# A change to a kernel

A Trainium2 kernel in raw Bass. Each change is traced through the code before it is run; then its result is given, and at the end why.

## The inputs

From the reference program:

~~~python
D_MODEL = 1024
BATCH = 1
SEQ = 512
DEPTH = 1
CHUNK = 64
CONV_CH = 512
CONV_WIDTH = 31
N_HEADS = 8
HEAD_DIM = 64
N_KV = 2
ATTN_W = N_HEADS * HEAD_DIM
IDX_HEADS = 8
IDX_DIM = 32
TOPK_MAX = 256
Q_BLOCK = 128
REL_BUCKETS = 32
REL_MAX_DIST = 128
N_GROUPS = 4
EXPERTS_PER_GROUP = 8
N_EXPERTS = N_GROUPS * EXPERTS_PER_GROUP
EXPERT_FF = 256
TOP_IN_GROUP = 2
EPS = 1e-6
SPLITS = (2 * CONV_CH, ATTN_W, N_KV * HEAD_DIM, N_KV * HEAD_DIM,
          IDX_HEADS * IDX_DIM, IDX_DIM, IDX_HEADS, D_MODEL, D_MODEL)
IN_COLS = 2 * CONV_CH + ATTN_W + 2 * N_KV * HEAD_DIM + IDX_HEADS * IDX_DIM + IDX_DIM + IDX_HEADS + 2 * D_MODEL
kernel_name = "hybrid_conv_dsa_hmoe_block"
_drawn_inputs = setup_inputs
def setup_inputs(seed: int = 0) -> dict:
    key = jax.random.key(seed)
    ks = jax.random.split(key, 24)
    nrm = lambda k, shape, scale: jax.random.normal(k, shape, jnp.float32) * scale
    D = D_MODEL
    return {
        "x": nrm(ks[0], (BATCH, SEQ, D), 1.0),
        "g_mix": 1.0 + nrm(ks[1], (DEPTH, D), 0.01),
        "w_in": nrm(ks[2], (DEPTH, D, IN_COLS), D ** -0.5),
        "conv_w": nrm(ks[3], (DEPTH, CONV_WIDTH, CONV_CH), CONV_WIDTH ** -0.5),
        "conv_b": nrm(ks[4], (DEPTH, CONV_CH), 0.01),
        "conv_ln_g": 1.0 + nrm(ks[5], (DEPTH, CONV_CH), 0.01),
        "conv_ln_b": nrm(ks[6], (DEPTH, CONV_CH), 0.01),
        "w_conv_out": nrm(ks[7], (DEPTH, CONV_CH, D), CONV_CH ** -0.5),
        "w_attn_out": nrm(ks[8], (DEPTH, ATTN_W, D), ATTN_W ** -0.5),
        "w_out": nrm(ks[9], (DEPTH, D, D), D ** -0.5),
        "rel_bias": nrm(ks[10], (REL_BUCKETS, N_HEADS), 0.5),
        "g_ffn": 1.0 + nrm(ks[11], (DEPTH, D), 0.01),
        "w_group_router": nrm(ks[12], (DEPTH, D, N_GROUPS), D ** -0.5),
        "b_group_router": nrm(ks[13], (DEPTH, N_GROUPS), 0.01),
        "w_expert_router": nrm(ks[14], (DEPTH, N_GROUPS, D, EXPERTS_PER_GROUP), D ** -0.5),
        "b_expert_router": nrm(ks[15], (DEPTH, N_GROUPS, EXPERTS_PER_GROUP), 0.01),
        "w_e_gate": nrm(ks[16], (DEPTH, N_EXPERTS, D, EXPERT_FF), D ** -0.5),
        "w_e_up": nrm(ks[17], (DEPTH, N_EXPERTS, D, EXPERT_FF), D ** -0.5),
        "w_e_down": nrm(ks[18], (DEPTH, N_EXPERTS, EXPERT_FF, D), EXPERT_FF ** -0.5),
        "g_final": 1.0 + nrm(ks[19], (D,), 0.01),
    }
def setup_inputs(seed=0):
    import zlib
    import numpy as np
    out = dict(_drawn_inputs(seed))
    spreads = {}
    factors = {'conv_ln_g': 16.42,
     'conv_ln_b': 15.753,
     'b_group_router': 23.119,
     'b_expert_router': 15.564,
     'g_final': 32.144,
     'g_mix': 3.13,
     'conv_b': 2.685,
     'g_ffn': 5.189}
    for name, (base, spread) in spreads.items():
        noise = np.random.default_rng([zlib.crc32(name.encode()), seed]).standard_normal(out[name].shape)
        drawn = base * np.exp(spread * noise) if base else spread * noise
        out[name] = __import__('jax').numpy.asarray(drawn.astype(out[name].dtype))
    for name, factor in factors.items():
        out[name] = (out[name] * factor).astype(out[name].dtype)
    return out
~~~

## The kernel

This version passes the check below. Parts that the changes do not touch are left out, as marked.

~~~python
from contextlib import ExitStack
import numpy as np
import concourse.bass as bass
from concourse import mybir
F32 = mybir.dt.float32
BF16 = mybir.dt.bfloat16
F32R = mybir.dt.float32r
I32 = mybir.dt.int32
U32 = mybir.dt.uint32
ALU = mybir.AluOpType
ACT = mybir.ActivationFunctionType
AX = mybir.AxisListType.X
P = 128
BANK = 512
NEG = -3.0e38
MASKED = -1.0e30
EPS = 1e-6
CHUNK = 64
HEAD_DIM = 64
TOPK = 128
BIG_ROW = 4096
BUCKET_STARTS = [0, 1, 2, 3, 4, 5, 6, 7, 8, 12, 16, 23, 32, 46, 64, 91]
def bucket_runs(lowest, highest):
    ends = [s - 1 for s in BUCKET_STARTS[1:]] + [1 << 20]
    runs = []
    for k in range(15, -1, -1):
        runs.append((-ends[k], -max(BUCKET_STARTS[k], 1), 16 + k))
    for k in range(16):
        runs.append((BUCKET_STARTS[k], ends[k], k))
    clipped = [(max(a, lowest), min(b, highest), k) for a, b, k in runs]
    return [(a, b, k) for a, b, k in clipped if a <= b]
def descending(ap):
    (part, (step, n)) = ap.ap
    return bass.AP(ap.tensor, ap.offset + step * (n - 1), [part, [-step, n]])
def spread(ap, axis, n):
    shape = list(ap.shape)
    shape.insert(axis, n)
    return ap.unsqueeze(axis).to_broadcast(shape)
def build(nc, x, g_mix, w_in, conv_w, conv_b, conv_ln_g, conv_ln_b, w_conv_out, w_attn_out, w_out,
          rel_bias, g_ffn, w_gr, b_gr, w_er, b_er, w_e_gate, w_e_up, w_e_down, g_final, out):
    _, T, D = x.shape
    TB = T // P
    KD = D // P
    C = conv_w.shape[2]
    CC = C // P
    TAPS = conv_w.shape[1]
    PAD = TAPS - 1
    POOL_TAPS = 18
    H = rel_bias.shape[1]
    NG, EG = w_er.shape[1], w_er.shape[3]
    NE = NG * EG
    FF = w_e_gate.shape[3]
    SLOTS = 32
    PAIRS = NE // 2
    RING = 4
    SETS = 3
    MAXT = 48
    assert PAIRS + (2 * T - PAIRS) // SLOTS < MAXT
    IH, ID = 8, 32
    LW = NG + NE
# ... lines 61 to 63 left out
    NSMALL = ID + IH
    h2_dram = nc.dram_tensor("h2_rows", (T, D), F32).ap()
    y_dram = nc.dram_tensor("expert_rows", (2 * T, D), F32).ap()
    h2_halves = h2_dram.rearrange("t (u n) -> (t u) n", u=2)
    y_halves = y_dram.rearrange("t (u n) -> (t u) n", u=2)
    bias_dram = nc.dram_tensor("bias_by_distance", (H, 640), F32).ap()
    with ExitStack() as ctx:
        def sb(name, shape, dt=F32):
            return ctx.enter_context(nc.sbuf_tensor(name, shape, dt))
        def sem(name):
            return ctx.enter_context(nc.semaphore(name))
        bank = [ctx.enter_context(nc.psum_tensor(f"bank{i}", [P, BANK], F32)) for i in range(8)]
        REG = 2 * 3 * 2048
# ... lines 77 to 94 left out
        def part(name, shape, at_):
            return nc.alloc_sbuf_tensor_at(name, shape, F32R, offset=at_).ap()
# ... lines 97 to 133 left out
        MOFF = [0, 128, 384, 768]
# ... lines 135 to 139 left out
        before = sb("before", [P, P], BF16)
# ... lines 141 to 168 left out
        def piece(words):
            cut[0] += words
            return gluf[:, cut[0] - words:cut[0]]
# ... lines 172 to 240 left out
        names = """consts_ready ss_done var_ready rstd_ready h_ready cv_mm cv_ev xt_mm hhi_ready hlo_ready
            g_ready w_hi w_lo unit_mm unit_ev index_lo glu_done conv_step vt_mm vt_ev ix_mm ix_relu ix_acc
            mask_ready conv_ready ln_mm yc_ready sq_ready lnvar_ready lnstd_ready diag_ready z_ready silu_ready s_hi s_lo
            qk_mm lg_done nm_ready ex_done ri_ready p_ready pt_mm pt_ev pv_mm ot_ev o_hi o_lo gate_ready branch_ev
            merged m_hi m_lo wo_mm wo_ev h2_ready x2_mm x2_ev wr_ready
            rt_mm exp_in exp_out m_ready rank_mm oh_ready tab_mm tab_ready gu_half gu_mm silu_g hid_ready
            hidT_mm hidT_ev y_mm yev_a xg_mm xtev_a xtev_v idx_copy y_add diagw_ready col_ready late_ready place_mm place_ev late_mm late_add o_ready dve_chain pool_chain
            ys_free rows_ready xg_ready sidx_copy conv_pool order_ready""".split()
        S = {n: sem(n) for n in names}
# ... lines 250 to 253 left out
        NPROJ = 1 + 2 * len(pair_col)
        AO0, CO0, WO0 = NPROJ, NPROJ + KD, NPROJ + 2 * KD
        WO1 = WO0 + KD // 2
        NUNIT = WO0 + KD
        FREE0 = 20
        def unit_raw(u):
            if u == 0:
                return wsm
            if u < AO0:
                q = (u - 1) % 2
                return win[(u - 1) // 2 % 2][:, :, q * P:(q + 1) * P]
            if u < WO0:
                n = (u - AO0) % KD
                return (wao if u < CO0 else wco)[:, :, n * P:(n + 1) * P]
            hf, kp = divmod(u - WO0, 4)
            return wout[hf][:, 2 * kp:2 * kp + 2, :]
        def unit_part(u, part_):
            raw = unit_raw(u)
            k, n = raw.shape[1], raw.shape[2]
            if u >= WO1:
                q, r = divmod(u - WO1, 2)
                return (o_part, s_part)[q][:, r, 2 * part_:2 * part_ + 2, :]
            return w_part[:, u % 2, part_, 0:k * n].rearrange("p (k n) -> p k n", k=k)
        def pair_at(s):
            return (s % NG) * (EG // 2) + s // NG
        place_rank = list(range(SETS)) + [SETS + r for r in (5, 0, 6, 7, 1, 8, 9, 2, 10, 3, 11, 4, 12)]
        assert sorted(place_rank) == list(range(PAIRS))
        def x2_T(turn):
            t = turn % 7
            return bm[:, t, :] if t < 4 else kT[:, t - 4, :] if t < 6 else xg
# ... lines 284 to 286 left out
        def branch_bank(u):
            return bank[(2, 3, 4, 0)[(u - AO0) % 4]]
        def wo_bank(hf, b):
            return (2, 3, 4, 0)[b] if hf else (6, 7, 1, 5)[b]
        late_turns = [(b, n) for b in range(TB) for n in range(2)]
        late_banks = (3, 4, 0, 1, 5, 6, 7, 2)
        def y_row(b, c):
            return yrow[:, 2 * ((b + 2) % TB) + c, :]
        w_in2 = w_in[0].rearrange("(p k) n -> p k n", k=KD)
        @block.sync
        def _(sp):
# ... lines 298 to 332 left out
            wo_in = w_out[0].rearrange("(k p) n -> p k n", p=P)
            for hf, before_ in ((0, CO0), (1, WO0)):
                sp.wait_ge(S["w_lo"], before_)
                sp.dma_start(wout[hf], wo_in[:, :, hf * BANK:(hf + 1) * BANK]).then_inc(ld_wout[hf], 16)
            sp.wait_ge(S["o_lo"], CC)
            sp.dma_start(g_ffn_bc, g_ffn.to_broadcast([P, D])).then_inc(ld_gbc, 16)
            def load_expert(slot, pair, e, half):
                rows = slice(half * (D // 2), (half + 1) * (D // 2))
                for m, w in enumerate((w_e_gate, w_e_up)):
                    sp.dma_start(w_gu[slot][:, e, m, half, :, :],
                                 w[0, bass.ds(pair * 2 + e, 1), rows, :].rearrange("a (p k) f -> p (a k) f", k=KD // 2))\
                        .then_inc(ld_gu[slot], 16)
            def load_half(slot, pair, half):
                for e in range(2):
                    load_expert(slot, pair, e, half)
            def load_down(slot, pair):
                for e in range(2):
                    sp.dma_start(w_dn[slot][:, e, :, :],
                                 w_e_down[0, bass.ds(pair * 2 + e, 1)].rearrange("a (j p) n -> p (a j) n", j=2))\
                        .then_inc(ld_dn[slot], 16)
# ... lines 353 to 407 left out
            def link(ins):
                done[0] += 1
                ins.then_inc(S["pool_chain"], 1)
                pool.wait_ge(S["pool_chain"], done[0])
# ... lines 412 to 443 left out
            def split_lo(u):
                pool.wait_ge(S["w_hi"], u + 1)
                g.tensor_tensor(unit_part(u, 1), unit_raw(u), unit_part(u, 0).bitcast(F32), ALU.subtract)\
                    .then_inc(S["w_lo"], 1)
            def conv_tap(j):
                c = CC - 1
                if j:
                    pool.wait_ge(S["conv_pool"], j)
                    link(g.tensor_scalar(bm[:, 1, :], glu[:, c, j:j + T], cv[:, c, j:j + 1], None, ALU.mult))
                    ins = g.tensor_tensor(yv[:, c, :], bm[:, 1, :], yv[:, c, :], ALU.add)
                else:
                    pool.wait_ge(S["glu_done"], CC)
                    pool.wait_ge(S["cv_ev"], 1)
                    ins = g.tensor_scalar(yv[:, c, :], glu[:, c, 0:T], cv[:, c, 0:1], cv[:, c, TAPS:TAPS + 1],
                                          ALU.mult, ALU.add)
                ins.then_inc(S["conv_pool"], 1)
# ... lines 460 to 487 left out
            def hold(n, free=None):
                ins = g.tensor_tensor(carrier[:, n:n + 1], mhalf[:], mhalf[:], ALU.add)
                if free is not None:
                    ins.then_inc(free, 1)
# ... lines 492 to 495 left out
            def gather(t, u):
                g.tensor_copy(gi1[:, u:u + 1], gidx[:, bass.ds(t, 1)] if not isinstance(t, int) else gidx[:, t:t + 1])\
                    .then_inc(S["idx_copy"], 1)
                pool.wait_ge(S["idx_copy"], t)
                hold(0)
                g.indirect_dma_start(out=ring[:, u, :], out_offset=None, in_=h2_halves,
                                     in_offset=bass.IndirectOffsetOnAxis(ap=gi1[:, u:u + 1], axis=0),
                                     bounds_check=last_token, oob_is_err=False).then_inc(gathered[u], 16)
# ... lines 504 to 547 left out
        def _(pe):
# ... lines 549 to 569 left out
            def products(out_, a_parts, b_parts, start, stop):
                turns = ((0, 0), (0, 1), (1, 0))
                for x_, (p, q) in enumerate(turns):
                    last = mm(out_, a_parts[p], b_parts[q], start=start and x_ == 0, stop=stop and x_ == 2)
                return last
            def k_steps(u, ks):
                w = [unit_part(u, p) for p in range(2)]
                for k in ks:
                    if k == 0:
                        pe.wait_ge(S["w_lo"], u + 1)
                        if u >= 2:
                            pe.wait_ge(S["unit_ev"], u - 1)
                        if u in (2, 3, 4):
                            pe.wait_ge(S["index_lo"], u - 1)
                    last = products(bank[u % 2][0:w[0].shape[2], :], [w[0][:, k, :], w[1][:, k, :]],
                                    [h_hi[:, k, :], h_lo[:, k, :]], k == 0, k == KD - 1)
                    if k == KD - 1:
                        last.then_inc(S["unit_mm"], 1)
            def project(u):
                k_steps(u, range(KD))
            def index_products(group):
                b, hb = 1 + group // 2, group % 2
                n = P * (b + 1)
                for i in range(4):
                    turn = 4 * group + i
                    if turn >= 4:
                        pe.wait_ge(S["ix_relu"], turn - 3)
                    rows = slice(32 * i, 32 * i + 32)
                    products(bank[2 + i][:, 0:n], [qi_part[rows, p, hb, b * P:(b + 1) * P] for p in range(2)],
                             [ki_part[rows, p, 0:n] for p in range(2)], True, True).then_inc(S["ix_mm"], 1)
            for u in range(4):
                project(u)
            for b in range(TB):
                last = tr(bank[7][:, b * IH:(b + 1) * IH], wiT[:, b * P:(b + 1) * P], ident[0:IH, 0:IH])
            last.then_inc(S["vt_mm"], 1)
            pe.wait_ge(S["index_lo"], 3)
            index_products(0)
            project(4)
            index_products(1)
            project(5)
            pe.wait_ge(ld_rows, 64)
            pe.wait_ge(S["vt_ev"], 1)
            for c in range(CC):
                last = tr(bank[7][:, c * (TAPS + 3):(c + 1) * (TAPS + 3)], cvrow[:, c * P:(c + 1) * P],
                          ident[0:TAPS + 3, 0:TAPS + 3])
            last.then_inc(S["cv_mm"], 1)
            pe.wait_ge(S["unit_ev"], 5)
            for b in range(TB):
                last = tr(bank[6][:, b * P:(b + 1) * P], vT[:, b * P:(b + 1) * P], ident[:])
            last.then_inc(S["vt_mm"], 1)
            for group, units in ((2, (6,)), (3, (7, 8)), (4, (9,)), (5, range(10, FREE0 - 1))):
                index_products(group)
                for u in units:
                    project(u)
            def logits(i, heads):
                b, gr = attn[i]
                n = P * (b + 1)
                if i == 0:
                    pe.wait_ge(S["consts_ready"], 2)
                elif b:
                    pe.wait_ge(S["mask_ready"], b)
                for r in heads:
                    if r == 0 and i:
                        pe.wait_ge(S["lg_done"], 4 * i)
                    if r == 3:
                        pe.wait_ge(S["lg_done"], 4 * i + 1)
                    mm(bank[2 + r % 3][:, 0:n], ident_b[:], mask_b[:, MOFF[b]:MOFF[b] + n], start=True, stop=False)
                for r in heads:
                    h = 4 * gr + r
                    lo = HEAD_DIM * (h % 2)
                    mm(bank[2 + r % 3][:, 0:n], qT[lo:lo + HEAD_DIM, h // 2, b * P:(b + 1) * P],
                       kT[lo:lo + HEAD_DIM, gr, 0:n], start=False, stop=True).then_inc(S["qk_mm"], 1)
            pe.wait_ge(S["ix_relu"], 24)
            pe.wait_ge(S["vt_ev"], 2)
            steps = [FREE0 * KD]
            def fill(n):
                end = min(steps[0] + n, NPROJ * KD)
                while steps[0] < end:
                    u, k = divmod(steps[0], KD)
                    upto = min(KD, k + end - steps[0])
                    k_steps(u, range(k, upto))
                    steps[0] += upto - k
            def transpose_probs(i, s):
                pe.wait_ge(S["p_ready"], i + 1)
                pe.wait_ge(S["pt_ev"], tiles_before[i] + s)
                for r in range(4):
                    last = tr(bank[6][:, r * P:(r + 1) * P], prob[i % 2][:, r, s * P:(s + 1) * P], ident[:])
                last.then_inc(S["pt_mm"], 1)
            def heads_out(i):
                b, gr = attn[i]
                pe.wait_ge(S["pt_ev"], tiles_before[i + 1])
                if i:
                    pe.wait_ge(S["ot_ev"], i)
                for s in range(b + 1):
                    for par in range(2):
                        lo = HEAD_DIM * par
                        last = mm(bank[7][lo:lo + HEAD_DIM, 0:2 * P],
                                  vrow[:, s, gr * HEAD_DIM:(gr + 1) * HEAD_DIM], pT[:, s, par::2, :],
                                  start=(s == 0), stop=(s == b))
                last.then_inc(S["pv_mm"], 1)
            logits(0, (0, 1, 2))
            project(FREE0 - 1)
            fill(2)
            logits(0, (3,))
            fill(14)
            steps_at = ((6, 3, 0), (3, 3, 0), (3, 3, 0), (4, 2, 1), (3, 2, 0), (0, 3, 0), (3, 3, 6), (5, 1, 0))
            for i, (b, gr) in enumerate(attn):
                if i + 1 < len(attn):
                    logits(i + 1, (0, 1, 2))
                fill(steps_at[i][0])
                if i + 1 < len(attn):
                    logits(i + 1, (3,))
                for s in range(b + 1):
                    transpose_probs(i, s)
                    fill(steps_at[i][1])
                heads_out(i)
                fill(steps_at[i][2])
            fill(NPROJ * KD)
            def channel_mean():
                pe.wait_ge(S["conv_ready"], 1)
                pe.wait_ge(S["conv_pool"], POOL_TAPS)
                for c in range(CC):
                    last = mm(bank[6][:], ones[:], yv[:, c, :], start=(c == 0), stop=(c == CC - 1))
                last.then_inc(S["ln_mm"], 1)
            def channel_variance():
                pe.wait_ge(S["sq_ready"], CC)
                for b in range(TB):
                    for c in range(CC):
                        last = mm(bank[7][:, b:b + 1], sT[:, c, b * P:(b + 1) * P], ones[:, 0:1],
                                  start=(c == 0), stop=(c == CC - 1))
                last.then_inc(S["ln_mm"], 1)
            def spread_rstd():
                pe.wait_ge(S["diag_ready"], 1)
                mm(bank[7][:], ones[:], score, start=True, stop=True).then_inc(S["ln_mm"], 1)
            pe.wait_ge(S["lg_done"], 4 * len(attn))
            def branch_out(u, parts):
                pe.wait_ge(S["w_lo"], u + 1)
                turn = u - AO0
                if turn >= 4:
                    pe.wait_ge(S["branch_ev"], turn - 3)
                if turn == 3:
                    pe.wait_ge(S["unit_ev"], NPROJ)
                w = [unit_part(u, p) for p in range(2)]
                for c in range(CC):
                    last = products(branch_bank(u)[:], [w[0][:, c, :], w[1][:, c, :]],
                                    [parts[:, 0, c, :], parts[:, 1, c, :]], c == 0, c == CC - 1)
                last.then_inc(S["unit_mm"], 1)
            pe.wait_ge(S["o_lo"], CC)
            channel_mean()
            for u in range(AO0, CO0):
                branch_out(u, o_part)
                if u == AO0 + 1:
                    channel_variance()
                if u == AO0 + 4:
                    spread_rstd()
            pe.wait_ge(S["s_lo"], CC)
            for u in range(CO0, WO0):
                branch_out(u, s_part)
            def merged_products(hf, b, u, kk):
                k = 2 * (u - WO0) % KD + kk
                return products(bank[wo_bank(hf, b)][:],
                                [m_hi[:, k, b * P:(b + 1) * P], m_lo[:, k, b * P:(b + 1) * P]],
                                [unit_part(u, p)[:, kk, :] for p in range(2)], k == 0, k == KD - 1)
            pe.wait_ge(S["unit_ev"], NPROJ)
            for u in range(WO0, WO1):
                pe.wait_ge(S["w_lo"], u + 1)
                pe.wait_ge(S["m_lo"], 2 * (u - WO0) + 2)
                for b in range(TB):
                    for kk in range(2):
                        last = merged_products(0, b, u, kk)
                last.then_inc(S["unit_mm"], 1)
            pe.wait_ge(S["branch_ev"], 2 * KD)
            def merged_rest(b, units):
                for u in units:
                    if b == 0:
                        pe.wait_ge(S["w_lo"], u + 1)
                    for kk in range(2):
                        last = merged_products(1, b, u, kk)
                if u == NUNIT - 1:
                    last.then_inc(S["wo_mm"], 1)
            def transpose_x2(b, hf):
                turn = x2_turns.index((b, hf))
                pe.wait_ge(S["wo_ev"], TB * hf + b + 1)
                if turn >= 2:
                    pe.wait_ge(S["x2_ev"], turn - 1)
                for kk in range(4):
                    k = 4 * hf + kk
                    last = tr(bank[6 + turn % 2][:, kk * P:(kk + 1) * P], xr[:, b, k * P:(k + 1) * P], ident[:])
                last.then_inc(S["x2_mm"], 1)
            def router_logits(b, hf):
                turn = x2_turns.index((b, hf))
                pe.wait_ge(S["x2_ev"], turn + 1)
                for k in range(4 * hf, 4 * hf + 4):
                    last = mm(bank[1][:, b * LW:(b + 1) * LW], x2_T(turn)[:, (k - 4 * hf) * P:(k - 4 * hf + 1) * P], wr[:, k, :],
                              start=(k == 0), stop=(k == KD - 1))
                if (b, hf) == (TB - 1, 1):
                    last.then_inc(S["rt_mm"], 1)
            rest = range(WO1, NUNIT)
            merged_rest(0, rest)
            transpose_x2(0, 0)
            transpose_x2(1, 0)
            merged_rest(1, rest)
            transpose_x2(0, 1)
            transpose_x2(2, 0)
            merged_rest(2, rest[0:2])
            pe.wait_ge(S["wr_ready"], 1)
            pe.wait_ge(S["wo_ev"], TB)
            router_logits(0, 0)
            router_logits(0, 1)
            transpose_x2(3, 0)
            transpose_x2(1, 1)
            merged_rest(2, rest[2:4])
            router_logits(1, 0)
            router_logits(1, 1)
            merged_rest(3, rest[0:1])
            transpose_x2(2, 1)
            merged_rest(3, rest[1:3])
            router_logits(2, 0)
            router_logits(2, 1)
            merged_rest(3, rest[3:4])
            router_logits(3, 0)
            transpose_x2(3, 1)
            router_logits(3, 1)
            pe.wait_ge(S["m_ready"], 1)
            pe.wait_ge(S["wo_ev"], 2 * TB)
            flat = lambda a: a[:, :, :].rearrange("p b e -> p (b e)")
            mm(bank[2][:, 0:TB * NE], before[:], flat(Mb), start=True, stop=False)
            mm(bank[2][:, 0:TB * NE], ones_b[:], flat(Mpre), start=False, stop=True)
            mm(bank[3][:, 0:NE], ones_b[:], Mtot, start=True, stop=True).then_inc(S["rank_mm"], 1)
            pe.wait_ge(S["xg_ready"], 1)
            pe.wait_ge(S["h2_ready"], TB)
            pe.wait_ge(S["x2_ev"], 2 * TB)
            for k in range(KD // 2):
                for half in range(2):
                    for b in range(TB):
                        rows = h2row[:, b, half * BANK:(half + 1) * BANK].rearrange("p (q k) -> p k q", k=KD // 2)
                        to = bank[6 + k // 2][:, k % 2 * P:(k % 2 + 1) * P].rearrange("p (e u n) -> p u e n", e=2, u=2)
                        last = mm(to[:, half, :, :], rows[:, k, :], first_hit[:, b, :, :],
                                  start=(b == 0), stop=(b == TB - 1))
                if k % 2:
                    last.then_inc(S["xg_mm"], 1)
            pe.wait_ge(S["oh_ready"], 1)
            for cc in range(2 * TB):
                for c in range(4):
                    last = mm(bank[4][32 * c:32 * c + 32, 0:2 * MAXT], ohlo[:, cc, :],
                              ohv[:, cc, :, c // 2 * MAXT:(c // 2 + 1) * MAXT], start=(cc == 0),
                              stop=(cc == 2 * TB - 1))
            last.then_inc(S["tab_mm"], 1)
            def transpose_tile(t):
                pe.wait_ge(S["xg_ready"], t + 1)
                view = xg.rearrange("p (q k) -> p k q", k=KD // 2)
                for k in range(KD // 2):
                    last = tr(bank[6 + k // 2][:, k % 2 * P:(k % 2 + 1) * P], view[:, k, :], ident[:])
                    if k % 2:
                        last.then_inc(S["xg_mm"], 1)
            def pair_tiles(n, slot, turn):
                first = pe.value_load(tab[0:1, n:n + 1] if isinstance(n, int) else tab[0:1, bass.ds(n, 1)],
                                      min_val=0, max_val=MAXT - 1)
                end = pe.value_load(tab[0:1, n + 1:n + 2] if isinstance(n, int) else tab[0:1, bass.ds(n + 1, 1)],
                                    min_val=1, max_val=MAXT - 1)
                with pe.Fori(first, end) as t:
                    pe.wait_ge(ld_gu[slot], 128 * turn + 128)
                    pe.wait_ge(S["xtev_a"], t + 1)
                    pe.wait_ge(S["xtev_v"], t + 1)
                    pe.wait_ge(S["hid_ready"], t + 1)
                    for half in range(2):
                        for k in range(KD // 2):
                            for c in range(4):
                                e, j = divmod(c, 2)
                                at_ = 64 * e + 32 * half
                                last = mm(bank[0][32 * c:32 * c + 32, 0:FF], xTs[:, k, at_:at_ + 32],
                                          w_gu[slot][:, e, :, half, k, j * P:(j + 1) * P],
                                          start=(half == 0 and k == 0), stop=(half == 1 and k == KD // 2 - 1))
                        if half == 0:
                            last.then_inc(S["gu_half"], 1)
                    last.then_inc(S["gu_mm"], 1)
                    transpose_tile(t + 1)
                    pe.wait_ge(S["hid_ready"], t + 2)
                    pe.wait_ge(S["hidT_ev"], t + 1)
                    tr(bank[1][:, 0:P], hid, ident[:]).then_inc(S["hidT_mm"], 1)
                    pe.wait_ge(S["hidT_ev"], t + 2)
                    pe.wait_ge(S["yev_a"], t + 1)
                    pe.wait_ge(ld_dn[slot], 32 * turn + 32)
                    for j in range(2):
                        for c in range(4):
                            e, n = divmod(c, 2)
                            at_ = 64 * e + 32 * j
                            last = mm(bank[2][32 * c:32 * c + 32, :], hidT[:, at_:at_ + 32],
                                      w_dn[slot][:, e, j, n * BANK:(n + 1) * BANK],
                                      start=(j == 0), stop=(j == 1))
                    last.then_inc(S["y_mm"], 1)
            with pe.Fori(0, PAIRS // SETS) as i:
                for slot in range(SETS):
                    pair_tiles(SETS * i + slot, slot, i)
            for n in range(PAIRS // SETS * SETS, PAIRS):
                pair_tiles(n, n % SETS, n // SETS)
            early = pe.value_load(tab[0:1, PAIRS + 1:PAIRS + 2], min_val=PAIRS - 2, max_val=MAXT - 3)
            pe.wait_ge(S["col_ready"], 1)
            for b in range(TB):
                last = tr(bank[5][:, b * P:(b + 1) * P], col_w[:, b, :], ident[:])
            last.then_inc(S["place_mm"], 1)
            pe.wait_ge(S["diagw_ready"], 1)
            def weighted_row(b):
                pe.wait_ge(ld_y[b][1], 16)
                if b == 2:
                    pe.wait_ge(S["place_ev"], 1)
                    pe.wait_ge(S["xtev_a"], early + 3)
                    pe.wait_ge(S["xtev_v"], early + 3)
                for n in range(2):
                    mm(bank[late_banks[2 * b + n]][:], diag[:, b, :], y_row(b, 1)[:, n * BANK:(n + 1) * BANK],
                       start=True, stop=False)
            def late_rows(b):
                for n in range(2):
                    if late_banks[2 * b + n] == 2:
                        pe.wait_ge(S["yev_a"], early + 3)
                    mm(bank[late_banks[2 * b + n]][:], place[:, b * P:(b + 1) * P], late[:, n, :],
                       start=(b == TB - 1), stop=True).then_inc(S["late_mm"], 1)
            weighted_row(0)
            pe.wait_ge(S["yev_a"], early + 3)
            pe.wait_ge(S["place_ev"], 1)
            late_rows(0)
            weighted_row(1)
            late_rows(1)
            weighted_row(2)
            late_rows(2)
            late_rows(3)
        @block.scalar
        def _(act):
            a = nc.scalar.activation
            act.dma_start(gmix, g_mix.to_broadcast([P, D])).then_inc(ld_gmix, 16)
            def split_hi(u):
                if u == 0:
                    act.wait_ge(ld_small, 16)
                elif u < AO0:
                    p = (u - 1) // 2
                    act.wait_ge(ld_win[p % 2], 16 * (p // 2) + 16)
                elif u < CO0:
                    act.wait_ge(ld_wao, 16)
                elif u < WO0:
                    act.wait_ge(ld_wco, 16)
                else:
                    act.wait_ge(ld_wout[(u - WO0) // 4], 16)
                if u >= WO1:
                    act.wait_ge(S["unit_mm"], CO0 if u < WO1 + 2 else WO0)
                elif u >= 2:
                    act.wait_ge(S["unit_mm"], u - 1)
                a(unit_part(u, 0), unit_raw(u), ACT.Copy).then_inc(S["w_hi"], 1)
            def unit_out(u):
                act.wait_ge(S["unit_mm"], u + 1)
                src = bank[u % 2]
                if u == 0:
                    for i in range(4):
                        a(ki_part[32 * i:32 * i + 32, 0, :], src[0:ID, :], ACT.Copy)
                    last = a(wiT, src[ID:ID + IH, :], ACT.Copy)
                elif u < 3:
                    last = a(qi_part[:, 0, u - 1, :], src[:], ACT.Copy)
                elif u == 3:
                    for gr in range(2):
                        for lo in range(2):
                            last = a(kT[64 * lo:64 * lo + 64, gr, :], src[64 * gr:64 * gr + 64, :], ACT.Copy)
                elif u == 4:
                    last = a(vT, src[:], ACT.Copy)
                elif u < 9:
                    last = a(qT[:, u - 5, :], src[:], ACT.Copy, scale=HEAD_DIM ** -0.5)
                elif u < 13:
                    last = a(glu[:, u - 9, PAD:PAD + T], src[:], ACT.Copy)
                elif u < 17:
                    last = a(sig[:, u - 13, :], src[:], ACT.Sigmoid)
                elif u < 25:
                    last = a(gB[:, u - 17, :], src[:], ACT.Copy)
                else:
                    last = a(gA[:, u - 25, :], src[:], ACT.Copy)
                last.then_inc(S["unit_ev"], 1)
            def step(u):
                split_hi(u + 2)
                unit_out(u)
            def index_relu(group):
                n = P * (2 + group // 2)
                for i in range(4):
                    turn = 4 * group + i
                    act.wait_ge(S["ix_mm"], turn + 1)
                    if turn >= 8:
                        act.wait_ge(S["ix_acc"], turn - 7)
                    a(relu[:, turn % 8, 0:n], bank[2 + i][:, 0:n], ACT.Relu).then_inc(S["ix_relu"], 1)
            for b in range(TB):
                act.wait_ge(ld_x[b], 16)
                a(gflat[:, b * D:(b + 1) * D], xr[:, b, :], ACT.Square, accum_out=ss[:, 0, b:b + 1])\
                    .then_inc(S["ss_done"], 1)
            for n in range(2 * TB):
                if n == 4:
                    split_hi(0)
                    split_hi(1)
                act.wait_ge(S["xt_mm"], n + 1)
                b, kh = n // 2, n % 2
                a(h_hi[:, 4 * kh:4 * kh + 4, b * P:(b + 1) * P],
                  bank[4 + n % 4][:].rearrange("p (k n) -> p k n", k=4), ACT.Copy).then_inc(S["hhi_ready"], 1)
            act.wait_ge(S["ss_done"], TB)
            for u in range(4):
                step(u)
            act.wait_ge(S["vt_mm"], 1)
            a(wi[:, :, :].rearrange("p b h -> p (b h)"), bank[7][:, 0:TB * IH], ACT.Copy,
              scale=float(ID * IH) ** -0.5).then_inc(S["vt_ev"], 1)
            index_relu(0)
            step(4)
            index_relu(1)
            step(5)
            act.wait_ge(S["cv_mm"], 1)
            a(cv[:, :, :].rearrange("p c n -> p (c n)"), bank[7][:, 0:CC * (TAPS + 3)], ACT.Copy)\
                .then_inc(S["cv_ev"], 1)
            act.wait_ge(S["vt_mm"], 2)
            a(vrow[:, :, :].rearrange("p b n -> p (b n)"), bank[6][:], ACT.Copy).then_inc(S["vt_ev"], 1)
            for group, units in ((2, (6,)), (3, (7, 8)), (4, (9,)), (5, range(10, FREE0))):
                index_relu(group)
                for u in units:
                    step(u)
            def exps(i, heads=range(4)):
                n = P * (attn[i][0] + 1)
                act.wait_ge(S["nm_ready"], i + 1)
                for r in heads:
                    last = a(prob[i % 2][:, r, 0:n], prob[i % 2][:, r, 0:n], ACT.Exp, bias=nm[:, i % 2, r:r + 1],
                             accum_out=sm[:, i % 2, r:r + 1])
                if 3 in heads:
                    last.then_inc(S["ex_done"], 1)
            def normalise(i):
                n = P * (attn[i][0] + 1)
                act.wait_ge(S["ri_ready"], i + 1)
                for r in range(4):
                    last = a(prob[i % 2][:, r, 0:n], prob[i % 2][:, r, 0:n], ACT.Copy, scale=ri[:, i % 2, r:r + 1])
                last.then_inc(S["p_ready"], 1)
            def probs_T(i, s):
                act.wait_ge(S["pt_mm"], tiles_before[i] + s + 1)
                if i and s == 0:
                    act.wait_ge(S["pv_mm"], i)
                a(pT[:, s, :, :].rearrange("p r n -> p (r n)"), bank[6][:], ACT.Copy).then_inc(S["pt_ev"], 1)
            def attn_high(gr):
                act.wait_ge(S["ot_ev"], len(attn) - 1 + gr)
                for c in range(2 * gr, 2 * gr + 2):
                    a(o_part[:, 0, c, :], oT[:, c, :], ACT.Copy).then_inc(S["o_hi"], 1)
            def gate(chunks, units):
                act.wait_ge(S["unit_ev"], units)
                a(chunks, chunks, ACT.Sigmoid).then_inc(S["gate_ready"], 1)
# ... lines 1011 to 1102 left out
            def x2_square(b):
                act.wait_ge(S["wo_ev"], TB + b + 1)
                a(h2row[:, b, :], xr[:, b, :], ACT.Square,
                  accum_out=ss[:, 1, b:b + 1]).then_inc(S["ss_done"], 1)
                act.wait_ge(S["ss_done"], TB + b + 1)
            def x2_out(turn):
                act.wait_ge(S["x2_mm"], turn + 1)
                a(x2_T(turn), bank[6 + turn % 2][:], ACT.Copy).then_inc(S["x2_ev"], 1)
# ... lines 1111 to 1126 left out
            def rows_T(t):
                act.wait_ge(S["xg_mm"], 2 * t + 1)
                a(xTs[:, 0:2, :].rearrange("p k n -> p (k n)"), bank[6][:, 0:2 * P], ACT.Copy).then_inc(S["xtev_a"], 1)
# ... lines 1130 to 1137 left out
            def hidden_gate(t):
                act.wait_ge(S["gu_mm"], t + 1)
                act.wait_ge(S["hid_ready"], t + 1)
                a(sil, bank[0][:, 0:P], ACT.Silu).then_inc(S["silu_g"], 1)
                rows_T(t + 1)
                act.wait_ge(S["y_mm"], t + 1)
# ... lines 1144 to 1161 left out
        def _(dve):
            v = nc.vector
            done = [0]
            def link(ins):
                done[0] += 1
                ins.then_inc(S["dve_chain"], 1)
                dve.wait_ge(S["dve_chain"], done[0])
            def mean_square(which, b):
                dve.wait_ge(S["ss_done"], TB * which + b + 1)
                v.tensor_scalar(ss[:, which, b:b + 1], ss[:, which, b:b + 1], 1.0 / D, EPS, ALU.mult, ALU.add)\
                    .then_inc(S["var_ready"], 1)
            dve.wait_ge(ld_gmix, 16)
            def h_low(n):
                dve.wait_ge(S["hhi_ready"], n + 1)
                b, kh = n // 2, n % 2
                at_ = (slice(None), slice(4 * kh, 4 * kh + 4), slice(b * P, (b + 1) * P))
                v.tensor_tensor(h_lo[at_], bank[4 + n % 4][:].rearrange("p (k n) -> p k n", k=4),
                                h_hi[at_].bitcast(F32), ALU.subtract).then_inc(S["hlo_ready"], 1)
# ... lines 1180 to 1234 left out
            HALF = T // 2
            taps_done = [0]
            acc = bank[5]
            def conv_half(n, hf):
                c, j = divmod(n, TAPS)
                if c == CC - 1:
                    j += POOL_TAPS
                cols = slice(hf * HALF, (hf + 1) * HALF)
                shifted = glu[:, c, hf * HALF + j:(hf + 1) * HALF + j]
                out_ = acc[:, cols] if j < TAPS - 1 else yv[:, c, cols]
                so_far = yv[:, c, cols] if c == CC - 1 and j == POOL_TAPS else acc[:, cols]
                if n:
                    dve.wait_ge(S["conv_step"], 2 * n + hf - 1)
                if c == CC - 1 and j == POOL_TAPS and hf == 0:
                    dve.wait_ge(S["conv_pool"], POOL_TAPS)
                if j == 0:
# ... lines 1251 to 1254 left out
            def conv_piece(taps):
                for n in range(taps_done[0], taps_done[0] + taps):
                    for hf in range(2):
                        conv_half(n, hf)
                taps_done[0] += taps
            def logits_out(i, heads):
# ... lines 1261 to 1275 left out
            def outputs_out(i):
                b, gr = attn[i]
                dve.wait_ge(S["pv_mm"], i + 1)
                v.tensor_copy(oT[:, 2 * gr:2 * gr + 2, b * P:(b + 1) * P],
                              bank[7][:, 0:2 * P].rearrange("p (j n) -> p j n", j=2)).then_inc(S["ot_ev"], 1)
# ... lines 1281 to 1283 left out
            def inverse_sums(i):
                dve.wait_ge(S["ex_done"], i + 1)
                v.reciprocal(ri[:, i % 2, :], sm[:, i % 2, :]).then_inc(S["ri_ready"], 1)
            def attn_low(gr):
                for c in range(2 * gr, 2 * gr + 2):
                    dve.wait_ge(S["o_hi"], c + 1)
                    v.tensor_tensor(o_part[:, 1, c, :], oT[:, c, :], o_part[:, 0, c, :].bitcast(F32), ALU.subtract)\
                        .then_inc(S["o_lo"], 1)
# ... lines 1292 to 1312 left out
            def attn_branch(n):
                dve.wait_ge(S["gate_ready"], 1 + n // 4)
                dve.wait_ge(S["unit_mm"], AO0 + n + 1)
                v.tensor_tensor(gB[:, n, :], gB[:, n, :], branch_bank(AO0 + n)[:], ALU.mult)\
                    .then_inc(S["branch_ev"], 1)
# ... lines 1318 to 1339 left out
            def merged_low(n):
                dve.wait_ge(S["m_hi"], n + 1)
                v.tensor_tensor(m_lo[:, n, :], gA[:, n, :], m_hi[:, n, :].bitcast(F32), ALU.subtract)\
                    .then_inc(S["m_lo"], 1)
# ... lines 1344 to 1355 left out
            for gr in range(NG):
                last = v.tensor_tensor(wr[:, :, NG + gr * EG:NG + (gr + 1) * EG], wr_e[:, gr, :, :],
                                       spread(gffn_T[:], 2, EG), ALU.mult)
            last.then_inc(S["wr_ready"], 1)
            dve.wait_ge(ld_gbc, 16)
            def residual(hf, b):
                v.tensor_tensor(xr[:, b, hf * BANK:(hf + 1) * BANK], xr[:, b, hf * BANK:(hf + 1) * BANK],
                                bank[wo_bank(hf, b)][:], ALU.add).then_inc(S["wo_ev"], 1)
            dve.wait_ge(S["unit_mm"], WO0 + 4)
            for b in range(TB):
# ... lines 1366 to 1371 left out
                    v.tensor_copy(x2_T(2 * TB - 1), bank[7][:]).then_inc(S["x2_ev"], 1)
# ... lines 1373 to 1383 left out
            def first_max(val, d, mxo, eqw, one, n):
                link(v.tensor_reduce(mxo, val, AX, ALU.max))
                link(v.tensor_tensor(d, val, spread(mxo, 2, n), ALU.subtract))
                link(v.scalar_tensor_tensor(eqw, d, 0.0, spread(rev[:, EG - n:EG], 1, TB), ALU.is_equal, ALU.mult))
                link(v.tensor_reduce(gs[:, 0, :], eqw, AX, ALU.max))
                link(v.tensor_tensor(one, eqw, spread(gs[:, 0, :], 2, n), ALU.is_equal))
# ... lines 1390 to 1494 left out
            def rows_T(t):
                dve.wait_ge(S["xg_mm"], 2 * t + 2)
                v.tensor_copy(xTs[:, 2:4, :].rearrange("p k n -> p (k n)"), bank[7][:, 0:2 * P])\
                    .then_inc(S["xtev_v"], 1)
            dve.wait_ge(S["tab_ready"], 2)
            def next_rows(t):
                dve.wait_ge(S["rows_ready"], t + 1)
                v.tensor_copy(xg, ring[:, (t + 1) % RING, :]).then_inc(S["xg_ready"], 1)
            def hidden(t):
                dve.wait_ge(S["silu_g"], t + 1)
                dve.wait_ge(S["hidT_mm"], t + 1)
                v.tensor_tensor(hid, sil, bank[0][:, P:2 * P], ALU.mult).then_inc(S["hid_ready"], 1)
                rows_T(t + 1)
                dve.wait_ge(S["hidT_mm"], t + 2)
                v.tensor_copy(hidT, bank[1][:, 0:P]).then_inc(S["hidT_ev"], 1)
# ... lines 1510 to 1512 left out
            def add_row(b, c):
                dve.wait_ge(ld_y[b][c], 16)
                v.scalar_tensor_tensor(xr[:, b, :], y_row(b, c), wts[:, c, b:b + 1],
                                       xr[:, b, :], ALU.mult, ALU.add).then_inc(S["y_add"], 1)
                dve.wait_ge(S["y_add"], b + c + 1)
            def add_late(k):
                b, n = late_turns[k]
                dve.wait_ge(S["late_mm"], k + 1)
                v.tensor_tensor(xr[:, b, n * BANK:(n + 1) * BANK], xr[:, b, n * BANK:(n + 1) * BANK],
                                bank[late_banks[k]][:], ALU.add).then_inc(S["late_add"], 1)
            def scale_out(b, cols):
                dve.wait_ge(S["rstd_ready"], 2 * TB + b + 1)
                v.scalar_tensor_tensor(xr[:, b, cols], xr[:, b, cols], rs[:, 2, b:b + 1], g_final_bc[:, cols],
                                       ALU.mult, ALU.mult).then_inc(S["o_ready"], 1)
# ... lines 1527 to 1550 left out
_INS = ["x", "g_mix", "w_in", "conv_w", "conv_b", "conv_ln_g", "conv_ln_b", "w_conv_out", "w_attn_out", "w_out",
        "rel_bias", "g_ffn", "w_group_router", "b_group_router", "w_expert_router", "b_expert_router",
        "w_e_gate", "w_e_up", "w_e_down", "g_final"]
def kernel(**inputs):
# ... lines 1555 to 1558 left out
    for name in _INS:
        a = np.ascontiguousarray(inputs[name])
        arrays[f"in_{name}"] = a
        args.append(nc.dram_tensor(f"in_{name}", a.shape, mybir.dt.from_np(a.dtype), kind="ExternalInput").ap())
    shape = tuple(inputs["x"].shape)
    args.append(nc.dram_tensor("out_0", shape, F32, kind="ExternalOutput").ap())
# ... lines 1565 to 1568 left out
~~~

## The check

Each version is built for the chip and then run in the instruction-level simulator with its race detector on. The run must end, and the outputs must be finite and agree with the reference within bounds. A version can fail by a data race, a semaphore race, a deadlock, NaN or inf, wrong values, a read of memory that it has not written, or a refusal by the build. The simulator fills memory that was never written with NaN and refuses most reads of bytes that still belong to an earlier tile.

## Change 1, to the kernel above

~~~diff
--- before.py
+++ after.py
@@ -772,24 +772,19 @@
             transpose_x2(0, 1)
             transpose_x2(2, 0)
             merged_rest(2, rest[0:2])
-            pe.wait_ge(S["wr_ready"], 1)
-            pe.wait_ge(S["wo_ev"], TB)
-            router_logits(0, 0)
-            router_logits(0, 1)
             transpose_x2(3, 0)
             transpose_x2(1, 1)
             merged_rest(2, rest[2:4])
-            router_logits(1, 0)
-            router_logits(1, 1)
             merged_rest(3, rest[0:1])
             transpose_x2(2, 1)
-            merged_rest(3, rest[1:3])
-            router_logits(2, 0)
-            router_logits(2, 1)
-            merged_rest(3, rest[3:4])
-            router_logits(3, 0)
-            transpose_x2(3, 1)
-            router_logits(3, 1)
+            merged_rest(3, rest[1:4])
+            pe.wait_ge(S["wr_ready"], 1)
+            pe.wait_ge(S["wo_ev"], TB)
+            for b in range(TB):
+                for hf in range(2):
+                    if (b, hf) == (TB - 1, 0):
+                        transpose_x2(TB - 1, 1)
+                    router_logits(b, hf)
             pe.wait_ge(S["m_ready"], 1)
             pe.wait_ge(S["wo_ev"], 2 * TB)
             flat = lambda a: a[:, :, :].rearrange("p b e -> p (b e)")
~~~

### Trace

1. The diff, in order.
 - Hunk a removes the waits `wr_ready >= 1` and `wo_ev >= TB` and `router_logits(0, *)` after `merged_rest(2, rest[0:2])`. These touch bank 1, `wr`, `x2_T`, `x2_ev`.
 - Hunk b removes `router_logits(1, *)` after `merged_rest(2, rest[2:4])`.
 - Hunk c joins `merged_rest(3, rest[1:3])` and `rest[3:4]` into `rest[1:4]`, and removes `router_logits(2, *)`, `(3, *)` and `transpose_x2(3, 1)` from their places.
 - Hunk d adds the two waits and a loop that issues all eight `router_logits`, with `transpose_x2(3, 1)` just before `router_logits(3, 0)`.

2. Turn numbers. `x2_turns` is not printed. The semaphore protocol in `transpose_x2` fits issue order: (0,0)=0, (1,0)=1, (0,1)=2, (2,0)=3, (3,0)=4, (1,1)=5, (2,1)=6, (3,1)=7. The new text issues transposes in that same sequence, so `x2_mm` reaches 1 to 8 in the same order and banks alternate 6, 7 as before.

3. Lifetime of `x2_T`. Line: `t = turn % 7`. Turns 0 to 3 sit in `bm` 0 to 3, 4 and 5 in `kT` 0 and 1, 6 in `xg`, and 7 returns to `bm[:, 0, :]`. Does turn 7 overwrite turn 0 before a delayed `router_logits(0, 0)` has read it? The copy for turn 7 is on the vector engine: `v.tensor_copy(x2_T(2 * TB - 1), bank[7][:])`. Its data comes from `transpose_x2(3, 1)`, whose last transpose increments `x2_mm` to 8. In the loop, b=0 hf=0 comes first, six logits groups are issued through (2,1), and only at (3,0) is the transpose issued. The Trainium skill's TensorE page states that MATMULs start and complete in program order, so by `x2_mm` = 8 the reads of `bm` 0 have completed. The wait above the copy is among left-out lines and is not altered. The special case in the loop is what keeps this slot safe.

4. Who increments `x2_ev`? The scalar engine's `x2_out` and, for turn 7, the vector copy. Could a wait for 7 be met by the vector increment while the scalar copy of turn 6 is still open? `router_logits(2, 1)` executes `pe.wait_ge(S["x2_ev"], 7)`. It precedes `transpose_x2(3, 1)` in the loop, so when that transpose is issued `x2_ev` is already 7 from the scalar engine alone. The vector increment can only be the eighth. Then `router_logits(3, 0)` waits for 5, already satisfied, and `(3, 1)` waits for 8. The semaphore keeps one meaning for each value.

5. Removed waits and the work now issued without them. `wo_ev >= TB` protected bank 1, because `wo_bank(0, 2)` is 1 and `residual(0, 2)` reads it. The wait now stands directly before the first write of logits to bank 1. Between the old and new places the tensor engine writes banks 6 and 7 (transposes) and 4 and 0 (`merged_rest(2, ...)`, `merged_rest(3, ...)`), never bank 1. `transpose_x2(3, 0)` itself waits `wo_ev >= 4`. The `wr_ready` wait precedes the first read of `wr`; transposes and merged products do not read `wr`. Both waits travelled with the code that needs them.

6. Waits along the new tensor queue, with TB = 4.
 - Turn 4, (3,0): `wo_ev >= 4`, `x2_ev >= 3`; turns 0 to 2 were issued earlier.
 - Turn 5, (1,1): `wo_ev >= 6`; `merged_rest(1, rest)` has already incremented `wo_mm` to 2. `x2_ev >= 4` needs turn 3, issued.
 - Turn 6, (2,1): `wo_ev >= 7` needs `wo_mm` 3, raised by `merged_rest(2, rest[2:4])` above it. `x2_ev >= 5` needs turn 4, issued.
 - Turn 7, (3,1): `wo_ev >= 8` needs `wo_mm` 4, raised by `merged_rest(3, rest[1:4])`. `x2_ev >= 6` is already past.

 Can another engine be waiting on a logits group that moved? Only (3,1) increments anything, `rt_mm`, and it is still last. `x2_square(3)` waits for `wo_ev` 8, whose products are now issued with fewer waits in front. No cycle is formed among the printed waits.

7. `merged_rest(3, rest[1:4])` is the old `rest[1:3]` followed by `rest[3:4]`: same units, same `kk` order, same bank 0. `u == NUNIT - 1` occurs once, so `wo_mm` gets one increment. `k == 0` for start falls in the unit `WO1`, that is `rest[0:1]`, unchanged.

8. Accumulation in bank 1. The Trainium skill's PSUM page says a `first_mm` matmul clears bits over the whole bank and quadrants. Does any group stay open when another starts? (b,0) then (b,1) run back to back for b = 0, 1, 2; for b = 3 the transpose comes before the group opens. Columns `b * LW` to `(b + 1) * LW` are disjoint, and k runs 0 to 3 then 4 to 7 in each group. A later start clears bits, not finished data. The sums have the same order as before.

9. Longer-lived buffers. `bm` 1 to 3, `kT` 1 and `xg` are now read after `wo_mm` reaches 4, which was formerly not so. Does anything write them in that gap? The printed writer of `xg` is `next_rows`, behind `tab_ready` and thus the routing results; printed `bm` writes in `conv_tap` belong to the convolution before. Loads and pool work in left-out lines (for instance after `load_down`) cannot be examined here; no printed line shows such a writer. Already in the old code `kT` 0, `bm` 0 and `wr` were read after `wo_mm` 4.

10. The remaining banks: transposes of turns 4 and 6 reuse bank 6, turns 5 and 7 bank 7, each behind `x2_ev >= turn - 1`, so the copy two turns earlier has finished. A collision between the tensor write and the scalar read on one bank is therefore excluded at each turn.

11. Weighing. The change delays work on the tensor queue without altering its operands. The riskiest access is turn 7's write to `bm[:, 0, :]` over turn 0's data; it is closed by the loop's placement of `transpose_x2(TB - 1, 1)` after `router_logits(0, 0)` and the in-order completion of matmuls. The ambiguity of `x2_ev` = 7 is closed by `router_logits(2, 1)` standing before that transpose. An unseen early writer of the staging buffers is the residual doubt. The forecast is a pass.

Verdict before the run: it passes the check (chance of passing: 88 in 100).

### Result

The version passed the check. It also gave the right result on a Trainium2 chip.

## Why change 1 passed

A near version failed with a semaphore race:

~~~text
SemaphoreRace: DVE (I-5445) increments semaphore 199:x2_ev from 7 to 8 and is not ordered after PE (I-3219)'s wait for it >= 7, which can be met by Activation (I-4285) (incremented it to 7) and also by this update: on hardware the wait may pass after either.
~~~

From that version to this one:

~~~diff
--- before.py
+++ after.py
@@ -783,5 +783,5 @@
             for b in range(TB):
                 for hf in range(2):
-                    if (b, hf) == (2, 0):
+                    if (b, hf) == (TB - 1, 0):
                         transpose_x2(TB - 1, 1)
                     router_logits(b, hf)
~~~

The delicate place is `x2_ev`, which two engines raise: the scalar engine's `x2_out` for turns 0 to 6 and the vector engine's `v.tensor_copy(x2_T(2 * TB - 1), bank[7][:])` for turn 7. `router_logits(2, 1)`, turn 6, waits for 7. That value means "turn 6 is copied" only if the vector increment is ordered after that wait, or after the scalar engine's increments that the wait counts.

The line that keeps it so is `if (b, hf) == (TB - 1, 0):`. With it, `transpose_x2(TB - 1, 1)` is issued after `router_logits(2, 1)`, so the vector copy, which needs that transpose, starts after the wait for 7.

The near version had `(2, 0)` there. The transpose then came before `router_logits(2, 0)` and `(2, 1)`. Of `x2_ev` it waits only for 6, so bank 7 could be copied and the vector increment made while the wait for 7 was still ahead. The message names this: DVE's update "from 7 to 8" is not ordered after PE's wait for `>= 7`, which Activation's increment or this one can meet. The rule comes from the message: a wait must not be reachable by an increment that it does not count and that is ordered neither after the wait nor after the increments that it counts.

The trace in hindsight. Step 4 decided it: it named the wait for 7, both incrementing engines and the loop position that orders them. Step 11 ranks the reuse of `bm[:, 0, :]` as the riskiest access, though the near version failed on `x2_ev`; step 3's "The special case in the loop is what keeps this slot safe" holds, since it puts the transpose after `router_logits(0, 0)`, but in the near version the transpose also follows `router_logits(0, 0)`, so `(2, 0)` keeps that slot too. What the choice of `(TB - 1, 0)` over `(2, 0)` decides is the semaphore. Step 2 inferred `x2_turns`, which is not printed, from the issue order of the transposes, and step 9 left unseen writers open; the pass in the simulator and the right result on the chip leave no sign of one.

To carry over. When work is moved past waits on a semaphore that two engines increment, check that each wait for an intermediate value is passed before the other engine's increment can be triggered, or that this increment is ordered after those that the wait counts.
